# A change to a kernel

A Trainium2 kernel in raw Bass. Each change is traced through the code before it is run; then its result is given, and at the end why.

## The inputs

From the reference program:

~~~python
D_MODEL = 1024
BATCH = 1
SEQ = 512
DEPTH = 2
GRID_W = 64
CTX_LEN = 256
N_BRANCH = 4
BRANCH_W = D_MODEL // 2
GDN_HEADS = 4
GDN_DK = BRANCH_W // GDN_HEADS
GDN_DV = BRANCH_W // GDN_HEADS
GDN_CONV = 4
GDN_CHUNK = 64
HY_W = BRANCH_W
HY_ORDER = 2
HY_CONV = 3
HY_EMB = 33
HY_BANDS = (HY_EMB - 1) // 2
HY_FH = 64
HY_DECAY_TARGET = 1e-2
HY_FAST_PCT = 0.3
HY_SLOW_PCT = 1.5
HY_MIN_DECAY = math.log(HY_DECAY_TARGET) / HY_SLOW_PCT
HY_MAX_DECAY = math.log(HY_DECAY_TARGET) / HY_FAST_PCT
GQA_HEADS = 4
GQA_KV = 2
GQA_HD = BRANCH_W // GQA_HEADS
DIFF_HEADS = 4
DIFF_HD = BRANCH_W // DIFF_HEADS
DIFF_QK = DIFF_HD // 2
Q_BLOCK = 128
ROPE_THETA = 10000.0
EPS = 1e-6
ALPHA = (2.0 * DEPTH) ** 0.25
BETA = (8.0 * DEPTH) ** -0.25
N_IN = (3 * GDN_HEADS * GDN_DK + 4 * GDN_HEADS + BRANCH_W + 4 * HY_W + 2 * GQA_HEADS * GQA_HD + 2 * GQA_KV * GQA_HD
        + 4 * DIFF_HEADS * DIFF_QK + DIFF_HEADS * DIFF_HD + BRANCH_W + N_BRANCH * D_MODEL)
F32 = jnp.float32
~~~

The reference program's inputs, by name, type and shape:

~~~text
x: float32 [1, 512, 1024]
c: float32 [1, 1024]
ctx: float32 [1, 256, 1024]
c_ctx: float32 [1024]
w_ada: float32 [2, 1024, 3072]
b_ada: float32 [2, 3072]
w_in: float32 [2, 1024, 11792]
gdn_conv: float32 [2, 4, 1536]
gdn_a_log: float32 [2, 2, 4]
gdn_dt_bias: float32 [2, 2, 4]
gdn_norm: float32 [2, 128]
hy_conv: float32 [2, 3, 1536]
hy_w1: float32 [2, 33, 64]
hy_b1: float32 [2, 64]
hy_w2: float32 [2, 64, 64]
hy_b2: float32 [2, 64]
hy_w3: float32 [2, 64, 64]
hy_b3: float32 [2, 64]
hy_w4: float32 [2, 64, 2048]
hy_freq: float32 [2, 64]
hy_bias: float32 [2, 2, 512]
gqa_qn: float32 [2, 128]
gqa_kn: float32 [2, 128]
diff_lam: float32 [2, 4, 64]
diff_norm: float32 [2, 128]
w_br: float32 [2, 4, 512, 1024]
w_out: float32 [2, 1024, 1024]
ln_g: float32 [2, 1024]
ln_b: float32 [2, 1024]
~~~

## The kernel

This version passes the check below. Parts that the changes do not touch are left out, as marked.

~~~python
import math
from contextlib import ExitStack
import numpy as np
import concourse.bass as bass
from concourse import mybir
D = 1024
LAT, CTX = 512, 256
TOK = LAT + CTX
DEPTH = 2
BW = D // 2
HEADS, HD = 4, 128
KV = 2
# ... lines 13 to 17 left out
P = 128
KT = D // P
LT, CT = LAT // P, CTX // P
NT = LT + CT
BT = BW // P
RAW, CONV = 3, 3
LEVELS = 7
# ... lines 25 to 30 left out
C_ID, C_LE, C_GT, C_GE, C_LT, C_ONE, C_SWAP, C_EPS = range(8)
# ... lines 32 to 70 left out
    def done(self, ins, name):
        ins.then_inc(self.sems[name], 1)
        self.made[name] = self.made.get(name, 0) + 1
    def own(self, name):
        self.eng.wait_ge(self.sems[name], self.made[name])
    def step(self, ins, name):
        self.done(ins, name)
        self.own(name)
    def take(self, name, n=1):
        self.due[name] = self.due.get(name, 0) + n
        self.eng.wait_ge(self.sems[name], self.due[name])
# ... lines 82 to 90 left out
def trunk(nc, A, out):
    es = ExitStack()
    with es:
        def sb(name, shape, dt=f32, stack=es):
            return stack.enter_context(nc.sbuf_tensor("t_" + name, shape, dt))
        names = ("stream_used", "w_hi", "w_ready", "fence_pe", "fence_act", "fence_dve", "act_step", "dve_step",
# ... lines 97 to 102 left out
                 "g_gm", "g_d", "g_ed", "g_kk", "g_qk", "g_m", "g_a", "g_mt", "g_at", "g_mt_ok", "g_at_ok", "g_x0",
                 "g_q", "g_q_ok", "g_p", "g_pt", "g_x", "g_y", "g_yb", "g_ktail", "g_ks", "g_r", "g_vn", "g_vn_ok",
                 "g_oi", "g_oa", "g_o1", "g_o2", "g_su", "g_s",
# ... lines 106 to 118 left out
        ps = es.enter_context(nc.psum_tensor("ps", [P, 8, 512], f32))
# ... lines 120 to 130 left out
        cst = sb("cst", [P, 8, P])
        masks = sb("masks", [P, 2, LEVELS, P], u8)
# ... lines 133 to 141 left out
        ident, ones, swap = cst[:, C_ID, :], cst[:, C_ONE, :], cst[:, C_SWAP, :]
        eps = cst[:, C_EPS, 0:1]
        eps128 = cst[:, C_EPS, 1:2]
        with ExitStack() as m:
            mrow = sb("mrow", [2, 3 * D], stack=m)
            bada = sb("bada", [2, 3 * D], stack=m)
            craw = sb("craw", [P, KT, 2], stack=m)
        fz = net[0:33, 0:TOK]
        farg = net[0:64, TOK:2 * TOK]
        fk = net[0:64, 2 * TOK:3 * TOK]
        fmid = net[0:64, 3 * TOK:4 * TOK]
        mlpw = net[0:64, 4 * TOK:4 * TOK + 192]
        mask_f = net[:, 0:2 * LEVELS * P]
# ... lines 155 to 160 stand in the diff
        dec = acc[:, 0:NT * BW].rearrange("p (i w) -> p i w", i=NT)
        hyb = acc[0:1, 3072:4096]
        sdf = acc[:, 4096:5120].rearrange("p (e w) -> p e w", e=2)
        hfb = acc[:, 5120:6144].rearrange("p (e w) -> p e w", e=2)
        with ExitStack() as m:
            uf = sb("uf", [P, 2, TOK], stack=m)
        with ExitStack() as m:
            qT, kT = sb("g_qT", [P, HEADS, TOK], stack=m), sb("g_kT", [P, HEADS, TOK], stack=m)
            gtok = sb("gtok", [P, NT, BW], stack=m)
            state = sb("state", [P, 2, BW], stack=m)
            ab = sb("ab", [P, NT, 16], stack=m)
            gs = sb("gs", [P, 10, NT * 8], stack=m)
            ec = sb("ec", [P, 5, NT * 8], stack=m)
            gsc = sb("gsc", [P, 4, NT * 8], stack=m)
            ssq = sb("ssq", [P, 4, NT * HEADS], stack=m)
# ... lines 176 to 181 left out
            with ExitStack() as m2:
                grp = sb("grp", [P, 2, 7, BW], stack=m2)
        ktok = acc[:, 0:NT * BW].rearrange("p (i w) -> p i w", i=NT)
        vtok = acc[:, NT * BW:2 * NT * BW].rearrange("p (i w) -> p i w", i=NT)
        with ExitStack() as m:
            z_hi, z_lo = sb("z_hi", [P, NT, BW], f32r, m), sb("z_lo", [P, NT, BW], f32r, m)
            y_hi, y_lo = sb("y_hi", [P, 4, 2, BW], f32r, m), sb("y_lo", [P, 4, 2, BW], f32r, m)
            hring = sb("hring", [P, 2, 2, BW], stack=m)
            hcv_all = sb("hcv", [P, 3 * BW], stack=m)
        hcv = hcv_all[:, 0:2 * TOK].rearrange("p (a t) -> p a t", a=2)
        ht = hcv_all[:, :].rearrange("p (a t) -> p a t", a=3)
        with ExitStack() as m:
            aq = sb("aq", [P, HEADS, TOK], stack=m)
            ak = sb("ak", [P, HEADS, TOK], stack=m)
            av = sb("av", [P, NT, BW], stack=m)
            atok = sb("atok", [P, NT, BW], stack=m)
# ... lines 198 to 200 left out
            asc = sb("asc", [P, 2, NT * HEADS], stack=m)
# ... lines 202 to 204 left out
            ass = sb("ass", [P, 3, NT * HEADS], stack=m)
# ... lines 206 to 220 left out
        def tiles(full):
            return NT if full else LT
        def streams(l):
            return ((0, 0, LT), (1, LT, CT))[:2 - l]
# ... lines 225 to 245 left out
        def chunk(t, d):
            return ((4, 5, 0, 1, 2, 3), (5, 4, 3, 2, 1, 0))[d][t]
        def items(l):
            return [(h, q) for h in range(HEADS) for q in range(tiles(l == 0))]
        def keys(q):
            return (0, TOK) if q < LT else (LAT, TOK)
        block = es.enter_context(nc.Block())
        @block.sync
        def _(sp):
# ... lines 255 to 276 left out
            def residual(l, i):
                src = A["h1"] if l else A["x"] if i < LT else A["ctx"]
                r0 = P * (i if l or i < LT else i - LT)
# ... lines 280 to 364 left out
            sp.wait_ge(sems["st_h"], 16 * (NT + LT))
# ... lines 366 to 378 left out
        def _(pe):
            ln = Lane(pe, sems)
            at, nslot, freed, owner = [0], [0], {}, {}
            def claim(*banks):
                for b in banks:
                    if b in owner:
                        name, n = owner.pop(b)
                        pe.wait_ge(sems[name], n)
            def lend(name, *banks):
                freed[name] = freed.get(name, 0) + 1
                for b in banks:
                    owner[b] = (name, freed[name])
# ... lines 391 to 403 left out
            def heads(bank, lhs, rhs):
                for h in range(HEADS):
                    c = slice(h * P, (h + 1) * P)
                    last = pe.matmul(ps[:, bank, c], lhs(h, c), rhs(h, c), start=True, stop=True)
                return last
            def turn(bank, src):
                for h in range(HEADS):
                    last = pe.transpose(ps[:, bank, h * P:(h + 1) * P], src[:, h * P:(h + 1) * P], ident)
                return last
            def project(full, reader):
# ... lines 414 to 422 left out
                lend(reader, 2 * i, 2 * i + 1)
            def spread(src, n, i, name, reader):
                claim(2 * i, 2 * i + 1)
                for t in range(n):
                    last = pe.transpose(slot(i)[:, t * P:(t + 1) * P], src(t), ident)
                ln.done(last, name)
                lend(reader, 2 * i, 2 * i + 1)
            def network(l, i):
# ... lines 431 to 436 left out
                claim(6, 7)
# ... lines 438 to 441 left out
            def ada(l):
# ... lines 443 to 445 left out
                for n in range(6):
                    claim(n % 4)
# ... lines 448 to 454 left out
                    lend("ada_row", n % 4)
# ... lines 456 to 460 left out
                claim(4)
                for j in range(16):
                    last = pe.transpose(ps[:, 4, 2 * j:2 * j + 2], mrow[0:2, j * P:(j + 1) * P], cst[0:2, C_ID, 0:2])
                ln.done(last, "ada_t")
                lend("ada_mod", 4)
                if l:
                    network(l, 2)
            def filters(l):
# ... lines 469 to 471 left out
                def taps(x, t):
# ... lines 473 to 475 left out
                    claim(2 * i, 2 * i + 1)
                    for e in range(2):
                        c0 = (2 * o + e) * BW
                        last = pe.matmul(slot(i)[:, e * BW:(e + 1) * BW], fact[0:64, (t0 + t) * P:(t0 + t + 1) * P],
                                         w4[:, c0:c0 + BW], start=True, stop=True)
                    ln.done(last, "f_h4")
                    lend("f_ps", 2 * i, 2 * i + 1)
# ... lines 483 to 493 left out
            def forward(st, nt, zh, zl, reader, between=None):
                for m in range(4 if st == 0 else 1):
                    hi, lo = piece()
                    for mm in range(1 if st == 0 else 2):
                        i = nslot[0] % 2
                        nslot[0] += 1
                        claim(2 * i, 2 * i + 1)
                        for e in range(2):
                            for t in range(nt):
                                c0 = ((mm * 2 + e) * nt + t) * P
                                last = mm3(slot(i)[:, e * BW:(e + 1) * BW], hi[:, c0:c0 + P], lo[:, c0:c0 + P],
                                           zh(e, t), zl(e, t), t == 0, t == nt - 1)
                        lend(reader, 2 * i, 2 * i + 1)
# ... lines 507 to 514 left out
            def gdn_project(l):
                full = l == 0
                def after(j):
                    if j < 4:
                        ln.take("q_sq")
                        claim(4 + 2 * (j % 2))
# ... lines 521 to 524 left out
                        lend("q_sum_ok", 4 + 2 * (j % 2))
# ... lines 526 to 534 left out
                claim(0, 1)
# ... lines 536 to 539 left out
                                   wab_lo[:, k * 16:(k + 1) * 16], k == 0, k == KT - 1)
                ln.done(last, "ab_ps")
                lend("ab_act", 0, 1)
                ln.take("k_norm")
                for h in range(HEADS):
                    spread(lambda t: ktok[:, t, h * P:(h + 1) * P], NT, 1 + h % 3, "k_t", "k_t_ok")
                ln.take("ab_g")
                claim(0)
                for x, c in enumerate((C_LE, C_GT, C_GE, C_LT, C_ONE)):
                    last = pe.matmul(ps[:, 0, 48 * x:48 * x + 48], cst[:, c, :], gs[:, 9, :], start=True, stop=True)
                ln.done(last, "cum_ps")
                lend("cum_exp", 0)
# ... lines 552 to 585 stand in the diff
                            if lv == 1:
                                ln.take("g_mt_ok")
                                ln.take("g_x0")
                            else:
                                ln.take("g_x")
# ... lines 591 to 596 stand in the diff
                            if lv > 1:
                                ln.take("g_y")
                            if lv < LEVELS - 1:
                                claim(B + 2)
                                ln.done(heads(B + 2, lambda h, c: grp[:, d, 4, c], lambda h, c: grp[:, d, 5, c]),
                                        "g_p")
                                lend("g_x", B + 2)
                            if lv <= IN_DVE:
                                lend("g_y")
                                continue
# ... lines 607 to 612 stand in the diff
                        claim(B + 1)
                        ln.done(heads(B + 1, lambda h, c: kT[:, h, tok], lambda h, c: state[:, d, c]), "g_ks")
                        lend("g_r", B + 1)
                    for d in range(2):
                        B = 4 * d
                        ln.take("g_y")
                        ln.take("g_yb")
                        ln.take("g_r")
                        claim(B + 2)
                        ln.done(heads(B + 2, lambda h, c: grp[:, d, 4, c], lambda h, c: grp[:, d, 0, c]), "g_vn")
                        lend("g_vn_ok", B + 2)
                    for d in range(2):
                        B, tok = 4 * d, slice(cc[d] * P, (cc[d] + 1) * P)
                        if outs[d]:
                            claim(B)
                            ln.done(heads(B, lambda h, c: qT[:, h, tok], lambda h, c: state[:, d, c]), "g_oi")
                            lend("g_o1", B)
                            ln.take("g_at_ok")
                        ln.take("g_vn_ok")
                        if t < NT - 1:
                            ln.take("g_ktail")
                            claim(B + 1)
                            ln.done(heads(B + 1, lambda h, c: grp[:, d, 3, c], lambda h, c: grp[:, d, 5, c]), "g_su")
                            lend("g_s", B + 1)
                        if outs[d]:
                            claim(B + 3)
                            ln.done(heads(B + 3, lambda h, c: grp[:, d, 6, c], lambda h, c: grp[:, d, 5, c]), "g_oa")
                            lend("g_o2", B + 3)
            def out_norm(l, tok):
                ln.take("on_x", tiles(l == 0))
                for h in range(HEADS):
                    spread(lambda t: tok[:, t, h * P:(h + 1) * P], tiles(l == 0), 2 + h % 2, "on_t", "on_ok")
            def merge(l):
# ... lines 646 to 649 left out
                for p in range(4):
# ... lines 651 to 653 left out
                    for dd in range(2):
                        i = 2 + dd
                        claim(2 * i, 2 * i + 1)
# ... lines 657 to 662 left out
                        lend("mg_acc", 2 * i, 2 * i + 1)
            def hyena(l):
# ... lines 665 to 671 left out
                for o in range(2):
# ... lines 673 to 678 left out
                    for st, t0, nt in streams(l):
# ... lines 680 to 682 left out
                        claim(4, 5, 6, 7)
# ... lines 684 to 695 left out
                        for j in range(4):
                            lend("hy_inv", 4 + j)
# ... lines 698 to 700 left out
            def attend(l, diff):
                full = l == 0
                nqk = 8 if diff else 6
                def after(j):
# ... lines 705 to 709 left out
                    claim(6)
                    ln.done(pe.matmul(ps[:, 6, :], swap, pT[:, j % 2, 0:LAT], start=True, stop=True), "at_sw")
                    if diff:
                        lend("at_qk", 6)
                        return
                    ln.take("at_sq")
                    if j < 4:
                        claim(7)
# ... lines 718 to 721 left out
                        lend("at_qk", 6, 7)
                    else:
                        claim(4, 5)
# ... lines 725 to 727 left out
                        lend("at_qk", 6)
                        lend("at_rs", 4, 5)
# ... lines 730 to 738 left out
                def scores(n):
                    h, q = its[n]
                    ka, kb = keys(q)
                    for c in range(nh):
                        i = (n * nh + c) % 2
                        claim(2 * i, 2 * i + 1)
# ... lines 745 to 808 left out
            for l in range(DEPTH):
# ... lines 810 to 817 left out
                out_norm(l, gtok)
# ... lines 819 to 836 left out
        def _(act):
            ln = Lane(act, sems)
            nslot, stage, high = [0], [0], [0]
            def split_next():
# ... lines 841 to 846 left out
                act.activation(whi[:, c % CONV, :], raw[:, s % RAW, :], ACT.Copy).then_inc(sems["w_hi"], 1)
# ... lines 848 to 855 left out
            def run(o, i, f, **kw):
                return act.activation(o, i, f, **kw)
# ... lines 858 to 884 left out
            def filters(l):
                for st, t0, nt, o in groups(l):
                    for m in range(4 if st == 0 else 1):
                        pieces_used()
                        for mm in range(1 if st == 0 else 2):
# ... lines 890 to 893 left out
                            ln.step(run(hstage[:, n % 2, :], s, ACT.Copy, scale=1.0 / (nt * P)), "f_stage")
# ... lines 895 to 907 left out
            def gdn_project(l):
                def tok(j):
# ... lines 910 to 913 left out
                    ln.done(run(dst[:, :, h * P:(h + 1) * P],
                                slot(2 + j % 2)[:, 0:TOK].rearrange("p (t c) -> p t c", t=NT), ACT.Copy), "kv_tok")
                for j in range(12):
# ... lines 917 to 919 left out
                    ln.done(run(gcv[:, j % 2, 0:w], s[:, 0:w], ACT.Copy, scale=par[:, 4 * j + 1:4 * j + 2]), "cv_tap")
                    ln.take("cv_done")
                    if j < 4:
                        ln.step(run(qT[:, j, 0:w], gcv[:, j % 2, 0:w], ACT.Silu), "act_step")
                        ln.lag("q_sum", 2)
                        ln.done(run(gsq[:, j % 2, 0:w], qT[:, j, 0:w], ACT.Square), "q_sq")
                    else:
                        ln.done(run(gsl[:, j % 2, :], gcv[:, j % 2, :], ACT.Silu), "cv_silu")
                    tok(j - 1)
                tok(11)
                ln.take("k_sum")
                run(ssq[:, 2, :], ssq[:, 0, :], ACT.Sqrt, scale=float(HD), bias=eps128)
                ln.done(run(ssq[:, 3, :], ssq[:, 1, :], ACT.Sqrt, bias=eps), "k_sd")
                ln.take("ab_z")
                run(gs[:, 4, :], gs[:, 2, :], ACT.Exp, scale=-1.0)
                run(gs[:, 8, 0:8], par[:, PAR_AL:PAR_AL + 8], ACT.Exp)
                ln.done(run(gsc[:, 0, :].rearrange("p (t c) -> p t c", t=NT), ab[:, :, 8:16], ACT.Sigmoid), "ab_act")
                for h in range(HEADS):
                    ln.take("k_t")
                    ln.done(run(kT[:, h, :], slot(1 + h % 3)[:, 0:TOK], ACT.Copy), "k_t_ok")
# ... lines 940 to 960 stand in the diff
            def out_norm(l, ss, w):
                n = HEADS * tiles(l == 0)
                ln.take("on_ss")
                ln.done(run(ss[:, 1, 0:n], ss[:, 0, 0:n], ACT.Sqrt, scale=1.0 / HD, bias=eps), "on_sd")
                for h in range(HEADS):
                    ln.take("on_t")
                    ln.done(run(oT[:, h, 0:width(l == 0)], slot(2 + h % 2)[:, 0:width(l == 0)], ACT.Copy, scale=w),
                            "on_ok")
            def merge(l):
                w = width(l == 0)
                for j in range(BT):
# ... lines 972 to 984 left out
            def conv_tap(l, ftile, j, last=False):
# ... lines 986 to 993 left out
                ln.done(run(hcv[:, j % 2, 0:w], s[:, 0:w], ACT.Copy, scale=par[:, c:c + 1]), "cv_tap")
            def hyena(l):
                w = width(l == 0)
                def tok(j):
                    nt = tiles(l == 0)
                    ln.take("hy_tr")
                    ln.done(run(z_hi[:, 0:nt, j * P:(j + 1) * P],
                                slot(2 + j % 2)[:, 0:w].rearrange("p (t c) -> p t c", t=nt), ACT.Copy), "hy_z_hi")
                for o in range(2):
                    for j in range(4):
                        conv_tap(l, (8 if o == 0 else 0) + j, j)
                        if j:
                            tok(j - 1)
                    tok(3)
                    for st, t0, nt in streams(l):
                        nslot[0] += 4 if st == 0 else 2
                        pieces_used(8 if st == 0 else 2)
                        for j in range(4):
                            ln.done(run(oT[:, j, t0 * P:(t0 + nt) * P], ps[:, 4 + j, 0:nt * P], ACT.Copy), "hy_inv")
# ... lines 1013 to 1015 left out
            def attend(l, diff):
                nqk, nv = (8, 4) if diff else (6, 2)
                def late(j):
                    if j >= nqk:
                        v = j - nqk
                        ln.take("at_vt")
                        ln.done(run(av[:, :, v * P:(v + 1) * P],
                                    slot(2 + j % 2)[:, 0:TOK].rearrange("p (t c) -> p t c", t=NT), ACT.Copy),
# ... lines 1024 to 1032 left out
                for j in range(nqk + nv):
# ... lines 1034 to 1041 left out
                    if j >= nqk:
                        ln.done(run(pT[:, j % 2, 0:w], s[:, 0:w], ACT.Copy), "at_vc")
                    elif diff:
                        ln.done(run(pT[:, j % 2, 0:w], s[:, 0:w], ACT.Copy), "at_xw")
                    else:
                        c = PAR_QN if j < 4 else PAR_KN
                        ln.done(run(pT[:, j % 2, 0:w], s[:, 0:w], ACT.Copy, scale=par[:, c:c + 1]), "at_xw")
# ... lines 1049 to 1062 left out
                def exps(n):
# ... lines 1064 to 1067 left out
                    for c in range(nh):
                        i = n * nh + c
                        ln.take("at_max")
                        sc = DQK ** -0.5 if diff else asc[:, 1, q * HEADS + h:q * HEADS + h + 1]
                        ln.done(run(prob[:, i % (2 * nh), 0:nk], slot(i % 2)[:, 0:nk], ACT.Exp, scale=sc,
                                    bias=amx[:, 0, 4 + i % 4:5 + i % 4], accum_out=amx[:, 1, i % 4:i % 4 + 1]), "at_exp")
                def put(n):
# ... lines 1075 to 1078 left out
                    ln.done(run(pT[:, n % 2, 0:nk], slot(2)[:, 0:nk], ACT.Copy), "at_pt_ok")
# ... lines 1080 to 1126 left out
        def _(dve):
# ... lines 1128 to 1134 left out
            def tt(o, a, b, op):
                return dve.tensor_tensor(o, a, b, op)
            def ts(o, a, s1, s2, op0, op1=None):
                if op1 is None:
                    return dve.tensor_scalar(o, a, s1, None, op0)
                return dve.tensor_scalar(o, a, s1, s2, op0, op1)
            def stt(o, a, s, b, op0, op1):
                return dve.scalar_tensor_tensor(out=o, in0=a, scalar=s, in1=b, op0=op0, op1=op1)
            def step(ins):
                ln.step(ins, "dve_step")
            def by_head(x):
                return x.rearrange("p (h c) -> p h c", h=HEADS)
            def over_heads(m):
                return m.unsqueeze(1).broadcast_to([P, HEADS, P])
# ... lines 1149 to 1231 left out
            def filters(l):
# ... lines 1233 to 1235 left out
                for x, (st, t0, nt, o) in enumerate(g):
# ... lines 1237 to 1239 left out
                    for t in range(nt):
# ... lines 1241 to 1243 left out
                        step(tt(hfb[:, 0, :], s[:, 0:BW], dec[:, t0 + t, :], ALU.mult))
                        ln.step(tt(hfb[:, 1, :], s[:, BW:2 * BW], dec[:, t0 + t, :], ALU.mult), "f_ps")
                        if t == 0:
                            step(dve.memset(hfb[0:1, 1, :], 0.0))
                        tt(sdf[:, 0, :], hfb[:, 0, :], hfb[:, 1, :], ALU.add)
                        step(tt(sdf[:, 1, :], hfb[:, 0, :], hfb[:, 1, :], ALU.subtract))
                        if t == 0:
                            step(tt(sdf[0:1, 0, :], sdf[0:1, 0, :], hyb[:, o * BW:(o + 1) * BW], ALU.add))
# ... lines 1252 to 1261 left out
            def conv(s, cv, full, taps, c0, signal):
                ln.take("cv_tap")
                todo = [(a, b, x) for x in range(taps) if x != 1 for a, b in segs(full)]
                for n, (a, b, x) in enumerate(todo):
                    w = par[:, c0 + x:c0 + x + 1]
                    if x == 0:
                        ins = stt(cv[:, a + 1:b], s[:, a:b - 1], w, cv[:, a + 1:b], ALU.mult, ALU.add)
                    else:
                        ins = stt(cv[:, a:b - x + 1], s[:, a + x - 1:b], w, cv[:, a:b - x + 1], ALU.mult, ALU.add)
# ... lines 1271 to 1274 left out
            def gdn_project(l):
                full = l == 0
                dve.wait_ge(sems["ld_ab"], 16 * (l + 1))
                step(dve.memset(ssq[:, 0, :], 1.0))
                split(wab[:, :], wab_hi[:, :], wab_lo[:, :], "ab_w")
                def late(j):
                    if j < 4:
                        ln.take("q_sum")
                        t = tiles(full)
                        dst = ssq[:, 0, :].rearrange("p (t h) -> p t h", h=HEADS)[:, 0:t, j]
# ... lines 1285 to 1291 left out
                kh = ktok.rearrange("p i (h d) -> p (i h) d", h=HEADS)
                sq = gtok[:, :, :].rearrange("p i (h d) -> p (i h) d", h=HEADS)
                step(tt(gtok[:, :, :], ktok, ktok, ALU.mult))
                ln.step(dve.tensor_reduce(ssq[:, 1, :], sq, AX.X, ALU.add), "k_sum")
# ... lines 1296 to 1299 left out
                step(tt(g0, ab[:, :, 0:8], par[:, PAR_DT:PAR_DT + 8].unsqueeze(1).broadcast_to([P, NT, 8]), ALU.add))
                step(ts(g[1], g[0], -1.0, None, ALU.mult))
                step(ts(g[3], g[0], 0.0, None, ALU.max))
                ln.done(tt(g[2], g[0], g[1], ALU.max), "ab_z")
                ln.take("ab_act")
                step(ts(g[5], g[4], 2.0, None, ALU.add))
# ... lines 1306 to 1308 left out
                step(ts(g[9], g[7], 1.0 / 19, 1.0 / 17, ALU.mult, ALU.add))
                for c in range(7, -1, -1):
                    step(tt(g[9], g[9], g[7], ALU.mult))
                    step(ts(g[9], g[9], 1.0 / (2 * c + 1), None, ALU.add))
                step(tt(g[9], g[9], g[6], ALU.mult))
                step(stt(g[9], g[9], 2.0, g[3], ALU.mult, ALU.add))
                ea = gs[:, 8, 0:8].unsqueeze(1).broadcast_to([P, NT, 8])
                g9 = g[9].rearrange("p (t c) -> p t c", t=NT)
                step(tt(g9, g9, ea, ALU.mult))
                ln.take("k_sd")
                step(dve.reciprocal(ssq[:, 2:4, :], ssq[:, 2:4, :]))
                ln.done(tt(kh, kh, ssq[:, 3, :].unsqueeze(2).broadcast_to([P, NT * HEADS, P]), ALU.mult), "k_norm")
                ln.done(ts(g[9], g[9], -1.0, None, ALU.mult), "ab_g")
                step(ts(gsc[:, 1, :], gsc[:, 0, :], -1.0, None, ALU.mult))
                step(dve.memset(gtok[:, :, :], 0.0))
                ln.step(dve.memset(state[:, :, :], 0.0), "g_s")
                ln.take("cum_exp")
                for d in range(2):
                    def dirs(x):
                        return x.rearrange("p (t d h) -> p t d h", t=NT, d=2)[:, :, d, :]
                    up = dirs(ec[:, 2 * d, :])
                    rq = ssq[:, 2, :].rearrange("p (t h) -> p t h", t=NT)
                    step(tt(dirs(gsc[:, 2, :]), up, rq, ALU.mult))
                    step(ts(dirs(gsc[:, 3, :]), up, -1.0, None, ALU.mult))
            def gdn_scan(l):
                g9 = gs[:, 9, :]
                def log_decays(t, d):
                    c = chunk(t, d)
# ... lines 1337 to 1373 stand in the diff
                            x, y = by_head(grp[:, d, 3, :]), by_head(grp[:, d, 4, :])
                            if lv < LEVELS - 1:
                                ln.take("g_p")
                                ln.step(dve.copy_predicated(x, over_heads(masks[:, d, lv, :]),
                                                            by_head(ps[:, B + 2, :])), "g_x")
                            if lv <= IN_DVE:
                                ln.step(dve.transpose(grp[:, d, 4, :], grp[:, d, 3, :]), "g_y")
                                continue
# ... lines 1382 to 1387 stand in the diff
                        ln.done(each(lambda h, s: ts(grp[:, d, 4, s], grp[:, d, 4, s], gsc[:, 0, i0 + h:i0 + h + 1],
                                                     None, ALU.mult)), "g_yb")
                        ln.take("g_ks")
                        ln.done(each(lambda h, s: stt(grp[:, d, 0, s], ps[:, 4 * d + 1, s],
                                                      gsc[:, 3, i0 + h:i0 + h + 1], vtok[:, c, s],
                                                      ALU.mult, ALU.add)), "g_r")
                        if t < NT - 1:
# ... lines 1395 to 1415 stand in the diff
                    step(tt(tmp, tok[:, i, :], tok[:, i, :], ALU.mult))
                    ins = dve.tensor_reduce(ss[:, 0, i * HEADS:(i + 1) * HEADS], by_head(tmp), AX.X, ALU.add)
                    if i == nt - 1:
                        ln.done(ins, "on_ss")
                    else:
                        step(ins)
                ln.take("on_sd")
                step(dve.reciprocal(ss[:, 1, 0:nt * HEADS], ss[:, 1, 0:nt * HEADS]))
                for i in range(nt):
                    x = by_head(tok[:, i, :])
                    r = ss[:, 1, i * HEADS:(i + 1) * HEADS].unsqueeze(2).broadcast_to([P, HEADS, P])
                    ln.done(tt(x, x, r, ALU.mult), "on_x")
            def merge(l, first):
# ... lines 1429 to 1436 left out
                for p in range(4):
# ... lines 1438 to 1440 left out
                    for dd in range(2):
# ... lines 1442 to 1448 left out
                        else:
                            step(tt(yv[:, 0:w], s[:, 0:w], sg[:, dd, 0:w], ALU.mult))
                            ln.step(tt(acc_f[:, k, 0:w], acc_f[:, k, 0:w], yv[:, 0:w], ALU.add), "mg_acc")
            def hyena(l):
# ... lines 1453 to 1460 left out
                for o in range(2):
# ... lines 1462 to 1470 left out
                    for st, t0, n in streams(l):
                        nf = 4 if st == 0 else 2
                        for m in range(nf):
# ... lines 1474 to 1479 left out
                            vc, vs = s[:, 0:BW], s[:, BW:2 * BW]
# ... lines 1481 to 1485 left out
                            step(tt(ht[:, 1, :], ht[:, 1, :], ht[:, 2, :], ALU.add))
# ... lines 1487 to 1496 left out
            def attend(l, diff):
# ... lines 1498 to 1503 left out
                if diff:
                    lp = par[:, PAR_LAM:PAR_LAM + 4 * DQK].rearrange("p (i c) -> p i c", i=4)
                    for i in range(2):
                        step(tt(lamt[:, :], lp[:, 2 * i, :], lp[:, 2 * i + 1, :], ALU.mult))
                        ln.step(dve.tensor_reduce(lam[:, i:i + 1], lamt[:, :], AX.X, ALU.add),
# ... lines 1509 to 1511 left out
                for j in range(nqk):
# ... lines 1513 to 1522 left out
                    if diff:
                        ln.step(tt(dst[:, 0:LAT], dst[:, 0:LAT], tmp, ALU.add), "at_qk")
                        continue
                    step(tt(dst[:, 0:LAT], dst[:, 0:LAT], tmp, ALU.add))
                    if j < 4:
                        ln.take("at_sum")
                        t = tiles(full)
                        a = asc[:, 0, :].rearrange("p (t h) -> p t h", h=HEADS)[:, 0:t, j]
# ... lines 1531 to 1539 left out
                if diff:
# ... lines 1541 to 1543 left out
                    step(ts(lam[:, 5:6], lam[:, 4:5], lam_init, None, ALU.subtract))
                    step(ts(lam[:, 6:7], par[:, PAR_DN:PAR_DN + 1], 1.0 - lam_init, None, ALU.mult))
# ... lines 1546 to 1579 left out
                def results(n):
                    h, q = its[n]
                    ln.take("at_pv")
                    dst = atok[:, q, h * P:(h + 1) * P] if diff else oT[:, h, q * P:(q + 1) * P]
                    ln.done(dve.tensor_copy(dst, ps[:, 6 + n % 2, 0:P]), "at_o")
# ... lines 1585 to 1655 left out
def shape_tables():
# ... lines 1657 to 1660 left out
    cst = np.zeros((P, 8, P), f)
# ... lines 1662 to 1669 left out
    masks = np.zeros((P, 2, LEVELS, P), f)
    for lv in range(LEVELS):
# ... lines 1672 to 1758 left out
~~~

## The check

Each version is built for the chip and then run in the instruction-level simulator with its race detector on. The run must end, and the outputs must be finite and agree with the reference within bounds. A version can fail by a data race, a semaphore race, a deadlock, NaN or inf, wrong values, a read of memory that it has not written, or a refusal by the build. The simulator fills memory that was never written with NaN and refuses most reads of bytes that still belong to an earlier tile. The race detector takes semaphore waits and drains, with what follows from them, as order. Queue order serves between TensorE's matmuls and transposes, except in the row-tile case below; on another engine it does not order a compute instruction's write after an earlier compute instruction's read, whatever the distance. It also counts as data races, when nothing orders them, two engines on one PSUM bank and 32-partition quadrant, reads included; two matmuls from different row tiles of one tiling mode into one bank and quadrant; and two Pool instructions in which different Q7 cores both read or both write the same 16 partitions, the cores being counted from each operand's start partition. A wait on an engine's compute instruction covers its earlier compute instructions. Most reads of SBUF or PSUM bytes last written under another tensor's name are refused, padding included.

## Change 1, to the kernel above

~~~diff
--- before.py
+++ after.py
@@ -155,6 +155,7 @@
         oT_flat = oT[:, :, :].rearrange("p a b -> p (a b)")
         w4 = oT_flat[0:64, 0:2048]
         fact = oT_flat[0:64, 2048:2048 + TOK]
+        m_buf = oT_flat[:, 0:2 * BW].rearrange("p (d w) -> p d w", d=2)
         with ExitStack() as m:
             sd_hi, sd_lo = sb("sd_hi", [P, 2, 2, 4, BW], f32r, m), sb("sd_lo", [P, 2, 2, 4, BW], f32r, m)
             hstage = sb("hstage", [P, 2, 1024], stack=m)
@@ -552,34 +553,37 @@
                 ln.take("k_t_ok", HEADS)
             def gdn_scan(l):
                 freed["g_s"] = freed.get("g_s", 0) + 1
+                def decays(t):
+                    for d in range(2):
+                        ln.take("g_gm")
+                        claim(4 * d)
+                        ln.done(pe.matmul(ps[:, 4 * d, :], cst[:, C_GE if d else C_LE, :], m_buf[:, d, :],
+                                          start=True, stop=True), "g_d")
+                        lend("g_ed", 4 * d)
+                def k_by_k(t):
+                    for d in range(2):
+                        tok = slice(chunk(t, d) * P, (chunk(t, d) + 1) * P)
+                        claim(4 * d)
+                        ln.done(heads(4 * d, lambda h, c: kT[:, h, tok], lambda h, c: kT[:, h, tok]), "g_kk")
+                        lend("g_m", 4 * d)
+                def turn_m():
+                    for d in range(2):
+                        ln.take("g_m")
+                        claim(4 * d)
+                        ln.done(turn(4 * d, m_buf[:, d, :]), "g_mt")
+                        lend("g_mt_ok", 4 * d)
+                decays(0)
+                k_by_k(0)
+                turn_m()
                 for t in range(NT):
                     cc = [chunk(t, d) for d in range(2)]
                     outs = [l == 0 or c < LT for c in cc]
                     for d in range(2):
                         B, tok = 4 * d, slice(cc[d] * P, (cc[d] + 1) * P)
-                        ln.take("g_gm")
-                        claim(B)
-                        ln.done(pe.matmul(ps[:, B, :], cst[:, C_GE if d else C_LE, :], grp[:, d, 0, :],
-                                          start=True, stop=True), "g_d")
-                        lend("g_ed", B)
-                        claim(B + 1)
-                        ln.done(heads(B + 1, lambda h, c: kT[:, h, tok], lambda h, c: kT[:, h, tok]), "g_kk")
-                        lend("g_m", B + 1)
                         if outs[d]:
                             claim(B + 2)
                             ln.done(heads(B + 2, lambda h, c: qT[:, h, tok], lambda h, c: kT[:, h, tok]), "g_qk")
                             lend("g_a", B + 2)
-                    for d in range(2):
-                        B = 4 * d
-                        ln.take("g_m")
-                        claim(B + 3)
-                        ln.done(turn(B + 3, grp[:, d, 1, :]), "g_mt")
-                        lend("g_mt_ok", B + 3)
-                        if outs[d]:
-                            ln.take("g_a")
-                            claim(B)
-                            ln.done(turn(B, grp[:, d, 0, :]), "g_at")
-                            lend("g_at_ok", B)
                     for lv in range(1, LEVELS):
                         for d in range(2):
                             B = 4 * d
@@ -591,6 +595,8 @@
                             claim(B + 1)
                             ln.done(heads(B + 1, lambda h, c: grp[:, d, 2, c], lambda h, c: grp[:, d, 3, c]), "g_q")
                             lend("g_q_ok", B + 1)
+                        if lv == LEVELS - 1 and t + 1 < NT:
+                            turn_m()
                         for d in range(2):
                             B = 4 * d
                             ln.take("g_q_ok")
@@ -607,6 +613,17 @@
                             claim(B + 3)
                             ln.done(heads(B + 3, lambda h, c: grp[:, d, 5, c], lambda h, c: grp[:, d, 4, c]), "g_pt")
                             lend("g_y", B + 3)
+                        if lv == 2:
+                            for d in range(2):
+                                if outs[d]:
+                                    ln.take("g_a")
+                                    claim(4 * d)
+                                    ln.done(turn(4 * d, grp[:, d, 0, :]), "g_at")
+                                    lend("g_at_ok", 4 * d)
+                        if lv == 3 and t + 1 < NT:
+                            decays(t + 1)
+                        if lv == 4 and t + 1 < NT:
+                            k_by_k(t + 1)
                     for d in range(2):
                         B, tok = 4 * d, slice(cc[d] * P, (cc[d] + 1) * P)
                         pe.wait_ge(sems["g_s"], 11 * l + 1 + (2 * (t - 1) + d + 1 if t else 0))
@@ -940,21 +957,31 @@
                 ln.take("cum_ps")
                 ln.done(run(ec[:, :, :], ps[:, 0, 0:240].rearrange("p (x c) -> p x c", x=5), ACT.Exp), "cum_exp")
             def gdn_scan(l):
-                for t in range(NT):
-                    outs = [l == 0 or chunk(t, d) < LT for d in range(2)]
+                def decays():
                     for d in range(2):
                         ln.take("g_d")
                         ln.done(run(grp[:, d, 1, :], ps[:, 4 * d, :], ACT.Exp), "g_ed")
+                def turned_m():
                     for d in range(2):
                         ln.take("g_mt")
-                        ln.done(run(grp[:, d, 2, :], ps[:, 4 * d + 3, :], ACT.Copy), "g_mt_ok")
-                        if outs[d]:
-                            ln.take("g_at")
-                            ln.done(run(grp[:, d, 6, :], ps[:, 4 * d, :], ACT.Copy), "g_at_ok")
+                        ln.done(run(grp[:, d, 2, :], ps[:, 4 * d, :], ACT.Copy), "g_mt_ok")
+                decays()
+                turned_m()
+                for t in range(NT):
+                    outs = [l == 0 or chunk(t, d) < LT for d in range(2)]
                     for lv in range(1, LEVELS):
                         for d in range(2):
                             ln.take("g_q")
                             ln.done(run(grp[:, d, 5, :], ps[:, 4 * d + 1, :], ACT.Copy), "g_q_ok")
+                        if lv == 2:
+                            for d in range(2):
+                                if outs[d]:
+                                    ln.take("g_at")
+                                    ln.done(run(grp[:, d, 6, :], ps[:, 4 * d, :], ACT.Copy), "g_at_ok")
+                        if lv == 3 and t + 1 < NT:
+                            decays()
+                        if lv == LEVELS - 1 and t + 1 < NT:
+                            turned_m()
                     for d in range(2):
                         ln.take("g_vn")
                         ln.done(run(grp[:, d, 5, :], ps[:, 4 * d + 2, :], ACT.Copy), "g_vn_ok")
@@ -1337,37 +1364,45 @@
                     m = cst[:, C_LT if d else C_GT, :]
                     for h in range(HEADS):
                         i = c * 8 + d * 4 + h
-                        last = ts(grp[:, d, 0, h * P:(h + 1) * P], m, g9[:, i:i + 1], None, ALU.mult)
+                        last = ts(m_buf[:, d, h * P:(h + 1) * P], m, g9[:, i:i + 1], None, ALU.mult)
                     ln.done(last, "g_gm")
+                def each(f):
+                    for h in range(HEADS):
+                        last = f(h, slice(h * P, (h + 1) * P))
+                    return last
+                def m_of(t):
+                    for d in range(2):
+                        i0 = chunk(t, d) * 8 + d * 4
+                        ln.take("g_ed")
+                        ln.take("g_kk")
+                        ln.step(each(lambda h, s: stt(m_buf[:, d, s], ps[:, 4 * d, s],
+                                                      gsc[:, 1, i0 + h:i0 + h + 1], grp[:, d, 1, s],
+                                                      ALU.mult, ALU.mult)), "g_m")
+                def first_x(d):
+                    x = by_head(grp[:, d, 3, :])
+                    step(dve.tensor_copy(x, over_heads(ident)))
+                    step(dve.copy_predicated(x, over_heads(masks[:, d, 0, :]), by_head(m_buf[:, d, :])))
+                    ln.step(dve.transpose(grp[:, d, 4, :], grp[:, d, 3, :]), "g_x0")
+                def results(t):
+                    for d in range(2):
+                        B, c = 4 * d, chunk(t, d)
+                        i0 = c * 8 + d * 4
+                        if l == 0 or c < LT:
+                            ln.take("g_oi")
+                            ln.step(each(lambda h, s: stt(gtok[:, c, s], ps[:, B, s], gsc[:, 2, i0 + h:i0 + h + 1],
+                                                          gtok[:, c, s], ALU.mult, ALU.add)), "g_o1")
+                            ln.take("g_oa")
+                            ln.step(tt(gtok[:, c, :], ps[:, B + 3, :], gtok[:, c, :], ALU.add), "g_o2")
+                for d in range(2):
+                    log_decays(0, d)
+                m_of(0)
+                for d in range(2):
+                    first_x(d)
                 for t in range(NT):
                     cc = [chunk(t, d) for d in range(2)]
                     outs = [l == 0 or c < LT for c in cc]
-                    def each(f):
-                        for h in range(HEADS):
-                            last = f(h, slice(h * P, (h + 1) * P))
-                        return last
-                    for d in range(2):
-                        log_decays(t, d)
-                    for d in range(2):
-                        B, c = 4 * d, cc[d]
-                        i0 = c * 8 + d * 4
-                        ln.take("g_ed")
-                        if outs[d]:
-                            ln.take("g_qk")
-                            step(each(lambda h, s: stt(grp[:, d, 0, s], ps[:, B + 2, s],
-                                                       ssq[:, 2, c * HEADS + h:c * HEADS + h + 1], grp[:, d, 1, s],
-                                                       ALU.mult, ALU.mult)))
-                            a = by_head(grp[:, d, 0, :])
-                            ln.done(tt(a, a, over_heads(cst[:, C_LE if d else C_GE, :]), ALU.mult), "g_a")
-                        ln.take("g_kk")
-                        ln.step(each(lambda h, s: stt(grp[:, d, 1, s], ps[:, B + 1, s],
-                                                      gsc[:, 1, i0 + h:i0 + h + 1], grp[:, d, 1, s],
-                                                      ALU.mult, ALU.mult)), "g_m")
-                    for d in range(2):
-                        m, x, y = by_head(grp[:, d, 1, :]), by_head(grp[:, d, 3, :]), by_head(grp[:, d, 4, :])
-                        step(dve.tensor_copy(x, over_heads(ident)))
-                        step(dve.copy_predicated(x, over_heads(masks[:, d, 0, :]), m))
-                        ln.step(dve.transpose(grp[:, d, 4, :], grp[:, d, 3, :]), "g_x0")
+                    if t:
+                        results(t - 1)
                     for lv in range(1, LEVELS):
                         for d in range(2):
                             B = 4 * d
@@ -1382,6 +1417,21 @@
                             ln.take("g_pt")
                             ln.step(dve.copy_predicated(y, over_heads(masks[:, 1 - d, lv, :]),
                                                         by_head(ps[:, B + 3, :])), "g_y")
+                        if lv == 1:
+                            for d in range(2):
+                                if outs[d]:
+                                    B, c = 4 * d, cc[d]
+                                    ln.take("g_qk")
+                                    step(each(lambda h, s: stt(grp[:, d, 0, s], ps[:, B + 2, s],
+                                                               ssq[:, 2, c * HEADS + h:c * HEADS + h + 1],
+                                                               grp[:, d, 1, s], ALU.mult, ALU.mult)))
+                                    a = by_head(grp[:, d, 0, :])
+                                    ln.done(tt(a, a, over_heads(cst[:, C_LE if d else C_GE, :]), ALU.mult), "g_a")
+                        if lv == 2 and t + 1 < NT:
+                            for d in range(2):
+                                log_decays(t + 1, d)
+                        if lv == 5 and t + 1 < NT:
+                            m_of(t + 1)
                     for d in range(2):
                         c = cc[d]
                         i0 = c * 8 + d * 4
@@ -1395,21 +1445,15 @@
                             ln.done(each(lambda h, s: ts(grp[:, d, 3, s], ktok[:, c, s],
                                                          ec[:, 2 * d + 1, i0 + h:i0 + h + 1], None, ALU.mult)),
                                     "g_ktail")
-                    for d in range(2):
-                        B, c = 4 * d, cc[d]
-                        i0 = c * 8 + d * 4
-                        if outs[d]:
-                            ln.take("g_oi")
-                            ln.step(each(lambda h, s: stt(gtok[:, c, s], ps[:, B, s], gsc[:, 2, i0 + h:i0 + h + 1],
-                                                          gtok[:, c, s], ALU.mult, ALU.add)), "g_o1")
-                        if t < NT - 1:
+                    if t < NT - 1:
+                        for d in range(2):
+                            i0 = cc[d] * 8 + d * 4
                             ln.take("g_su")
                             ln.step(each(lambda h, s: stt(state[:, d, s], state[:, d, s],
-                                                          ec[:, 4, i0 + h:i0 + h + 1], ps[:, B + 1, s],
+                                                          ec[:, 4, i0 + h:i0 + h + 1], ps[:, 4 * d + 1, s],
                                                           ALU.mult, ALU.add)), "g_s")
-                        if outs[d]:
-                            ln.take("g_oa")
-                            ln.step(tt(gtok[:, c, :], ps[:, B + 3, :], gtok[:, c, :], ALU.add), "g_o2")
+                            first_x(d)
+                results(NT - 1)
             def out_norm(l, tok, ss, tmp):
                 nt = tiles(l == 0)
                 for i in range(nt):
~~~

### Trace

1. Hunks in order.
   - Setup: `m_buf` is a view of `oT_flat[:, 0:1024]` as [P, 2, 512]. It overlaps `w4`.
   - TensorE, head of the scan: `decays`, `k_by_k` and `turn_m` all work on bank 4d, with semaphores g_gm, g_d, g_kk, g_m, g_mt. They run once before the loop. The old blocks that used banks B, B+1 and B+3 go. The g_qk matmuls stay on B+2.
   - TensorE, levels: `turn_m` in level 6, g_at after level 2, `decays(t+1)` after level 3, `k_by_k(t+1)` after level 4.
   - ScalarE: the same stages, writing grp 1, grp 2 and grp 6, all reading bank 4d.
   - VectorE, head: `log_decays` writes `m_buf`. `m_of`, `first_x` and `results` are new functions. The g_qk/g_a block leaves the head of t.
   - VectorE, levels: g_a work after level 1, `log_decays(t+1)` after level 2, `m_of(t+1)` after level 5.
   - VectorE, tail: the state update is followed by `first_x(d)`. Outputs move to `results(t-1)` in the next trip.

2. `m_buf` bytes. `log_decays(0, d)` writes all four 128-column blocks per direction before `done(last, "g_gm")`, and the matmul in `decays` follows `ln.take("g_gm")`. These bytes are written before they are read, and under the name oT. Whether a late load or reader of `w4` is still live depends on lines left out, so nothing is concluded there. `m_buf` is fp32 in SBUF. `m_of` has one PSUM input (`ps[:, 4*d, s]`) and one SBUF tensor (`grp[:, d, 1, s]`), which keeps to the limit of one PSUM tensor input.

3. Prologue, t=0. VectorE: g_gm twice, then `m_of(0)` takes g_ed and g_kk. TensorE: g_d on banks 0 and 4, lent to g_ed. `k_by_k(0)` claims the same banks and so waits g_ed 1 and 2, which ScalarE gives in `decays()`. Then g_kk twice, `m_of` gives g_m twice, `turn_m` gives g_mt twice, ScalarE copies into grp 2, and VectorE runs `first_x` for both d. Does anything circle? No: each wait is met by an engine already past its own waits.

4. Trip t=0, l=0, TensorE. Both `outs` are true because `l == 0`. For d=0, B=0: `claim(B + 2)`, then `"g_qk"`, then `lend("g_a", B + 2)`. This sets owner[2] = ("g_a", 1). For d=1, owner[6] = ("g_a", 2). The level loop begins. Level 1 takes g_mt_ok and g_x0, both supplied by step 3, claims bank 1 and issues g_q, then the same on bank 5. ScalarE copies both into grp 5 and raises g_q_ok to 2.

5. Level 1, second TensorE loop, d=0. `ln.take("g_q_ok")` passes. `if lv > 1` is false. `if lv < LEVELS - 1` is 1 < 6, so `claim(B + 2)` runs. What owns bank 2? Only the g_qk lend of step 4 has touched it, since g_q uses B+1. So the claim pops ("g_a", 1) and executes `pe.wait_ge(sems["g_a"], 1)` before the g_p matmuls.

6. Who raises g_a to 1? The only printed increment is in the added VectorE block `if lv == 1:`, ending in `ln.done(tt(a, a, over_heads(...), ALU.mult), "g_a")`. That block is indented at the level of the `for d in range(2)` loop, after the whole loop for level 1. The loop's first act for d=0 is, under the same `lv < LEVELS - 1`, `ln.take("g_p")`. At this point g_p is still 0, because TensorE is held ahead of its first g_p matmul by step 5.

7. Can some other path break the circle? At t=0 `if t: results(t - 1)` is skipped, so VectorE reaches `take("g_p")` directly after `first_x`. The branch `lv <= IN_DVE` only comes after the g_p wait on VectorE and after the g_p matmul on TensorE, so the unseen value of IN_DVE does not matter. The removed head block was where g_a used to be raised, ahead of the level loop. Its removal takes the release away from before the claim. ScalarE raises neither semaphore; after level 1 it waits for more g_q. So TensorE waits g_a >= 1 and VectorE waits g_p >= 1, each raised only behind the other's wait. Every schedule meets this in the first trip of layer 0.

8. Remaining places, as if level 1 had been passed. grp 1 for t+1 is written by ScalarE after g_d, which follows g_gm, issued by VectorE after its g_a reads of grp 1. That order closes.
   - grp 2 is overwritten after ScalarE has taken both level-6 g_q and the later g_mt, so its TensorE readers are done.
   - grp 0: g_r is written after g_ks, which TensorE issues after the g_at transposes, so the read is over.
   - Bank 4d: g_at waits for g_o1 through its claim. `results(t-1)` opens trip t on VectorE and takes g_oi before the level work, so that release comes in time. `decays(t+1)` waits g_at_ok, `k_by_k` waits g_ed, `turn_m` waits g_m, and g_oi waits g_mt_ok.
   - `first_x(d)` rewrites grp 3 and grp 4 after g_su. g_su comes after g_vn on TensorE, whose matmuls complete in program order, so both readers are finished.

9. Could something be met before the hang? The prologue's accesses in step 3 are each behind a take or a step: `m_of` rewrites `m_buf` in place after g_ed, and ScalarE had waited for the g_d matmul that read it. Bank 4d passes back to TensorE through g_ed, g_m and g_mt_ok, and on to its readers through g_d, g_kk and g_mt. No printed line gives a race or an illegal operand ahead of level 1. The only open point is an unseen user of the oT bytes.

10. Weighing. The circle between the claim of bank B+2 (g_a) and `take("g_p")` is certain at l=0, t=0, lv=1, d=0. Nothing else printed is a fault. The forecast is a deadlock in the first trip of the first layer's scan, with TensorE held on g_a and VectorE held on g_p.

Verdict before the run: it deadlocks (chance of passing: 2 in 100).

### Result

The version deadlocked.

~~~text
DeadlockException: Deadlock detected!
simulate(): machine quiescent with 47 timeline(s) still parked — deadlock:
  core 0 I-177: parked on SemWait { wait: SyncWait { sync_type: semaphore, id: 102, ant_name: Some("w_ready"), wait_mode: sem_ge_imm, wait_value: Some(26), wait_reg: None }, receive_overhead_ns: 0 }
  core 0 I-19301: parked on SemWait { wait: SyncWait { sync_type: semaphore, id: 159, ant_name: Some("g_q"), wait_mode: sem_ge_imm, wait_value: Some(3), wait_reg: None }, receive_overhead_ns: 8 }
  core 0 I-22411: parked on SemWait { wait: SyncWait { sync_type: semaphore, id: 161, ant_name: Some("g_p"), wait_mode: sem_ge_imm, wait_value: Some(1), wait_reg: None }, receive_overhead_ns: 7 }
[cut]
~~~

## Trying a fix

Steps 5 to 7 found it: I-22411, parked on g_p >= 1, is VectorE; I-19301, on g_q >= 3, is ScalarE in level 2, fed by TensorE, which is held on g_a. Bank B+2 must pass from g_p to g_qk only after level 1.

~~~diff
--- before.py
+++ after.py
@@ -579,10 +579,4 @@
                     cc = [chunk(t, d) for d in range(2)]
                     outs = [l == 0 or c < LT for c in cc]
-                    for d in range(2):
-                        B, tok = 4 * d, slice(cc[d] * P, (cc[d] + 1) * P)
-                        if outs[d]:
-                            claim(B + 2)
-                            ln.done(heads(B + 2, lambda h, c: qT[:, h, tok], lambda h, c: kT[:, h, tok]), "g_qk")
-                            lend("g_a", B + 2)
                     for lv in range(1, LEVELS):
                         for d in range(2):
@@ -614,4 +608,12 @@
                             ln.done(heads(B + 3, lambda h, c: grp[:, d, 5, c], lambda h, c: grp[:, d, 4, c]), "g_pt")
                             lend("g_y", B + 3)
+                        if lv == 1:
+                            for d in range(2):
+                                if outs[d]:
+                                    B, tok = 4 * d, slice(cc[d] * P, (cc[d] + 1) * P)
+                                    claim(B + 2)
+                                    ln.done(heads(B + 2, lambda h, c: qT[:, h, tok], lambda h, c: kT[:, h, tok]),
+                                            "g_qk")
+                                    lend("g_a", B + 2)
                         if lv == 2:
                             for d in range(2):
~~~

Level 1's g_p no longer waits for g_a. The moved claim waits for g_x, which VectorE raises before it takes g_qk, and level 2's g_p waits for a g_a that VectorE raises before its next take of g_p. All counts stay the same. The remaining risk is a left-out user of the oT bytes under m_buf, or a fault later in the scan that the deadlock hid. Both look less likely than a pass. Chance of passing: 85 in 100.

The patched version passed the check.

The pass confirms that `m_buf` and the rest of the rewritten scan hold under the check; the patched version was not run on a chip. The patch cures the fault, but issues the g_qk matmuls only after level 1's matmuls and holds them until level 1's g_x. "Bank B+2 must pass from g_p to g_qk only after level 1" is too strong: raising g_a before VectorE's level loop, as before the change, also breaks the circle.

## Why change 1 failed

A bank lent against a semaphore turns its next `claim` into a wait, so the increment has to come before anything that VectorE can reach only after that claim. The rule comes from `claim` and `lend` themselves. Before the change the same lend was safe, because VectorE did the g_a work before its level loop.

A chip would hang too (not run): the Trainium skill names an unsatisfiable set of semaphore waits as a cause of kernel hangs.

The trace in hindsight. The forecast was right. Steps 5 and 6 decided it, and step 7 correctly set aside the unseen `IN_DVE`, since both the g_p matmul and its wait precede that branch. The result settles that the run reached the level-1 waits. TensorE's own wait on g_a is not in the printed part of the message; it follows from the code. The doubt about other users of the oT bytes rested on left-out lines; the patched version passed with the same `m_buf`, so the check found no fault there. The same pass bears out step 8's reading of the later places as far as the check goes.

To carry over. When a consumer's work is moved to a later place on its engine, look up every bank lent against its semaphore, and check that the next claim of that bank does not hold back something the consumer must take first.
